# A change to a kernel

A Trainium2 kernel in raw Bass. Each change is traced through the code before it is run; then its result is given, and at the end why.

## The inputs

From the reference program:

~~~python
D_MODEL = 1024
BATCH = 1
SEQ = 256
DEPTH = 2
N_MEM = 256
EPS = 1e-6
MOBA_HEADS = 8
MOBA_HEAD_DIM = 64
MOBA_BLOCK = 256
MOBA_TOPK = 3
MOBA_Q_CHUNK = 64
A_WIDTH = MOBA_HEADS * MOBA_HEAD_DIM
POOL_WINDOWS = (2, 4, 8, 16)
POOL_GROUP = 128
POOL_WIDTH = POOL_GROUP * len(POOL_WINDOWS)
EV_IN = 3 * A_WIDTH + POOL_WIDTH
EV_MIX = A_WIDTH + POOL_WIDTH
SGU_GROUPS = 4
SGU_GROUP = 128
SGU_CHUNK = 128
SGU_WIDTH = SGU_GROUPS * SGU_GROUP
DN_HEADS = 4
DN_HEAD_DIM = 128
DN_WIDTH = DN_HEADS * DN_HEAD_DIM
DN_CONV = 4
DN_CHUNK = 64
OD_SPLITS = [2 * SGU_WIDTH, 2 * SGU_WIDTH + 3 * DN_WIDTH,
             2 * SGU_WIDTH + 4 * DN_WIDTH, 2 * SGU_WIDTH + 4 * DN_WIDTH + DN_HEADS]
OD_IN = 2 * SGU_WIDTH + 4 * DN_WIDTH + 2 * DN_HEADS
OD_MIX = SGU_WIDTH + DN_WIDTH
XATTN_HEADS = 4
XATTN_HEAD_DIM = D_MODEL // XATTN_HEADS
D_FF = 256 * ((8 * D_MODEL // 3 + 255) // 256)
FFN_CONV = 3
N_EVEN = (DEPTH + 1) // 2
N_ODD = DEPTH // 2
RET_HEADS = 4
RET_DK = 256
NSA_HD = 64
def setup_inputs(seed=0):
    out = dict(first_inputs(seed))
    for name, value in second_inputs(seed + 1).items():
        if name != "x":
            out[name + "_2"] = value
    return out
def setup_inputs(seed=0):
    import zlib
    import numpy as np
    out = dict(_drawn_inputs(seed))
    spreads = {}
    factors = {'mem_norm': 8.0,
     'norm_xattn': 8.0,
     'sgu_ln_g': 8.0,
     'sgu_ln_b': 8.0,
     'sgu_b': 6.03,
     'dn_norm_g': 6.533,
     'norm_mix_g_2': 5.153,
     'cmp_pos_k_2': 8.0,
     'cmp_pos_v_2': 8.0,
     'norm_ffn_g_2': 5.214,
     'norm_final_g_2': 5.466}
    for name, (base, spread) in spreads.items():
        noise = np.random.default_rng([zlib.crc32(name.encode()), seed]).standard_normal(out[name].shape)
        drawn = base * np.exp(spread * noise) if base else spread * noise
        out[name] = __import__('jax').numpy.asarray(drawn.astype(out[name].dtype))
    for name, factor in factors.items():
        out[name] = (out[name] * factor).astype(out[name].dtype)
    return out
~~~

## The kernel

This version passes the check below. Parts that the changes do not touch are left out, as marked.

~~~python
from contextlib import ExitStack
import math
import numpy as np
import concourse.bass as bass
from concourse import mybir
F32 = mybir.dt.float32
F32R = mybir.dt.float32r
ALU = mybir.AluOpType
ACT = mybir.ActivationFunctionType
AX = mybir.AxisListType
P = 128
SEQ = 256
# ... lines 13 to 28 left out
NSA_HEADS, NSA_GROUPS, NSA_HD = 16, 2, 64
CMP_LEN, CMP_STRIDE = 32, 16
N_CMP = (SEQ - CMP_LEN) // CMP_STRIDE + 1
BUCKETS = 32
CMP_SEEN = (P - CMP_LEN) // CMP_STRIDE + 1
CMP_SHIFT = P // CMP_STRIDE
CMP_TILES = [(0, n) for n in range(CMP_SEEN)] + [(1, n) for n in range(CMP_SHIFT)]
assert N_CMP == CMP_SHIFT + CMP_SEEN
RING = 2
UNIT = 4096
PIECE = 512
# ... lines 40 to 54 left out
def constants():
# ... lines 56 to 79 left out
    end = np.arange(N_CMP) * CMP_STRIDE + CMP_LEN - 1
# ... lines 81 to 85 left out
    bucket = np.where(dist < 0, BUCKETS, np.where(dist < 16, dist, np.minimum(large, BUCKETS - 1)))
# ... lines 87 to 120 left out
        self.full, self.empty = full, empty
# ... lines 122 to 130 left out
    def wait_full(self, eng, key):
        b, n = self.uses[key]
        eng.wait_ge(self.full[b], n + 1)
# ... lines 134 to 138 left out
        self.sem, self.names, self.marked = sem, names, 0
# ... lines 140 to 143 left out
    def after(self, name, i=0):
        return self.sem, i * len(self.names) + self.names.index(name) + 1
def build(nc, I, consts, out):
    ctx = ExitStack()
    with ctx:
        def sb(name, shape, dtype=F32):
            return ctx.enter_context(nc.sbuf_tensor(name, shape, dtype))
        def sem(name):
            return ctx.enter_context(nc.semaphore(name))
# ... lines 153 to 164 left out
        cmpbias = sb("cmpbias", [P, TT, N_CMP, NSA_HEADS])
        rel = sb("rel", [BUCKETS + 1, NSA_HEADS])
# ... lines 167 to 177 left out
        nothing = sb("nothing", [P, P + PIECE], F32R)
# ... lines 179 to 246 left out
        d_ws, d_wsT = (PT[:, j * 512:(j + 1) * 512].rearrange("p (a b) -> p a b", a=4) for j in range(2))
        bias, o = at(0, NSA_HEADS, 384)
        c_decay, o = at(o, RET_HEADS, 384)
        c_cos, o = at(o, SEQ)
        c_sin, o = at(o, SEQ)
        c_cmp, o = at(o, TT, N_CMP)
        c_fold, o = at(o, 32)
        assert o <= HIDDEN_AT
        a2 = HIDDEN_AT
        r_qT, o = at(a2, KT, SEQ)
        r_kT, o = at(o, KT, SEQ)
        r_v, o = at(o, RET_HEADS, TT, RET_DV)
        r_g, o = at(o, TT, 2048)
        R_decay, o = at(o, RET_HEADS, 384)
        assert o <= REGION, o
        n_qT, o = at(a2 + 2048, KT, SEQ)
        y_ret, _ = at(a2, TT, D)
        n_ks, o = at(o, NSA_GROUPS, SEQ)
        n_kw, o = at(o, NSA_GROUPS, SEQ)
        n_vs, o = at(o, TT, NSA_GROUPS, NSA_HD)
        n_vw, o = at(o, TT, NSA_GROUPS, NSA_HD)
        n_kc, o = at(o, NSA_GROUPS, 16)
        n_vc, o = at(o, 2, NSA_GROUPS, P)
        n_pc, o = at(o, TT, NSA_HEADS, 32)
        n_pcT, o = at(o, 4, SEQ)
        n_gate, o = at(o, TT, 48)
        n_w2, o = at(o, 2, 2, NSA_HD)
        n_hT, o = at(o, 2, 2, 32)
        n_s, o = at(o, 2, 2 * NSA_HEADS)
        assert o <= REGION, o
        parts = hidden[:, :, :, :].rearrange("p a b c -> p (a b c)")[:, 0:32 * SEQ].rearrange("p (k n) -> p k n", n=SEQ)
        rt_lo, rt_hi = parts[:, 0:16, :], parts[:, 16:32, :]
        n_x = [E[:, 2 + j, :].rearrange("p (l c) -> p l c", l=16) for j in range(2)]
        n_hid = [E[:, j, 0:256] for j in range(2)]
        g_hi, g_lo = f_hi, f_lo
        assert a2 <= HIDDEN_AT
        o = HIDDEN_AT + 2 * FF_TILES * SEQ
        g_s = []
        for _ in range(2):
            v, o = at(o, 2, SEQ)
            g_s.append(v)
        d_sq = d_mixT
# ... lines 289 to 294 stand in the diff
        bank = [ctx.enter_context(nc.psum_tensor(f"bank{b}", [P, 512], F32)) for b in range(8)]
        full = [sem(f"bank_full{b}") for b in range(8)]
        empty = [sem(f"bank_empty{b}") for b in range(8)]
        landed = [[sem(f"half{j}_landed{s}") for j in range(2)] for s in range(RING)]
        unit_read = sem("unit_read")
        w_hi_ready = sem("w_hi_ready")
        w_lo_ready = sem("w_lo_ready")
        piece_started = sem("piece_started")
        rt_hi_ready = sem("rt_hi_ready")
        mixed_hi_ready = sem("mixed_hi_ready")
        mem_split = sem("mem_split")
        x_hi_ready = sem("x_hi_ready")
        ident_loaded = sem("ident_loaded")
        first_rows = sem("first_rows")
        nothing_ready = sem("nothing_ready")
        first_quarter = sem("first_quarter")
        final_square = sem("final_square")
        out_done = sem("out_done")
        gained = sem("gained")
        x_second = sem("x_second")
        row_loads = sem("row_loads")
        table_loads = sem("table_loads")
        x_loads = sem("x_loads")
        mem_loads = sem("mem_loads")
        const_loads = sem("const_loads")
        params_loaded = sem("params_loaded")
# ... lines 321 to 326 stand in the diff
        ms_ready = sem("mean_square_ready")
        rstd_ready = sem("rstd_ready")
        xn_ready = sem("xn_ready")
        xs_ready = sem("xs_ready")
        ff_scaled = sem("ff_scaled")
        vec_ready = sem("vec_ready")
        zero_ready = sem("zero_ready")
        max_ready = sem("max_ready")
        exp_ready = sem("exp_ready")
        p_ready = sem("p_ready")
        ff_in = sem("ff_in")
        ff_conv = sem("ff_conv")
        ff_act = sem("ff_act")
        ff_h = sem("ff_h")
        sgu = sem("sgu_rstd")
        sgu_stats = sem("sgu_stats")
        dn_act = sem("dn_act_steps")
        dn_dve = sem("dn_dve_steps")
        dn_pool = sem("dn_pool_steps")
        rotated = sem("rotated")
        gn_var = sem("gn_variance")
        gn_rstd = sem("gn_rstd")
        gn_out = sem("gn_out")
        nsa_dve = sem("nsa_dve_steps")
        nsa_act = sem("nsa_act_steps")
        stored = sem("stored")
        units = []
        BY_COLUMN_HALVES = {f"{L}up{j}" for L in range(4) for j in range(FF_UNITS)}
        def unit(lst, name, halves):
            lst.append((name, [half if isinstance(half, list) else [half] for half in halves]))
        def column_half(s, j):
            return ring[:, s, j * 2048:(j + 1) * 2048].rearrange("p (k n) -> p k n", k=KT)
        def cols(lst, name, w, c0, width, by_columns=False):
            v = lambda s: ring[:, s, 0:KT * width].rearrange("p (k n) -> p k n", k=KT)
            src = w[:, c0:c0 + width].rearrange("(k p) n -> p k n", p=P)
            if by_columns:
                BY_COLUMN_HALVES.add(name)
                unit(lst, name, [(lambda s, j=j: column_half(s, j), src[:, :, j * 256:(j + 1) * 256]) for j in range(2)])
                return
            unit(lst, name, [(lambda s, a=a: v(s)[:, a:a + 4, :], src[:, a:a + 4, :]) for a in (0, 4)])
        def rows(lst, name, w, r0, nk):
# ... lines 368 to 397 left out
        for i in range(2):
# ... lines 399 to 416 left out
            BY_COLUMN_HALVES.add(f"{L}kk")
# ... lines 418 to 529 left out
        B = Banks(full, empty)
# ... lines 531 to 541 left out
        xs_table = xs[0:NSA_HEADS, 0, 0:3 * P]
        scratch = nc.dram_tensor("distance_table", (P, NSA_HEADS, 3 * P), F32, kind="Internal").ap()
# ... lines 544 to 552 left out
        def causal_block1():
            return [Pair(("A", m), m, m, n_exp=m, bias=(c_causal, c_causal), gates=None,
# ... lines 555 to 557 left out
                         half=m % 2, first=True, last=True, o_key=("AO", m // 2), o_first=m % 2 == 0, o_last=m % 2 == 1,
# ... lines 559 to 565 left out
        def nsa_heads(i):
            out = []
            gates = n_gate.rearrange("p t (a g) -> p a t g", g=3)
            for m in range(NSA_HEADS // 2):
                for b, (kk, vv) in enumerate(((n_ks, n_vs), (n_kw, n_vw))):
                    g, n = m // 4, 2 * m + b
                    out.append(Pair(("N", i, n), 12 + 16 * i + n, n, n_exp=4 + 16 * i + n,
# ... lines 573 to 576 left out
                                    half=m % 2, first=b == 0, last=b == 1, o_key=("NO", i, m // 2),
# ... lines 578 to 582 left out
        def _(pe):
# ... lines 584 to 608 left out
            def split_channel_major(name, x_hi, x_lo, key=None, second_half=None, before_last=None):
                b0 = 2 * (index[name] % 2)
                for p in range(PIECES):
# ... lines 612 to 616 left out
                    if open_bank and name in AFTER_NORM:
                        mm(bank[b][:, :], nothing[:, 0:P], nothing[:, P:P + PIECE], start=True, stop=False)
# ... lines 619 to 754 left out
            def heads(hs, first=0, behind=None):
                n = len(hs)
                for step in range(first, n + 3):
# ... lines 758 to 761 left out
                    if step == first and behind:
# ... lines 763 to 783 left out
            def values(pair):
# ... lines 785 to 788 left out
                first = kw["first"]
# ... lines 790 to 792 left out
                if kw["extra"] is not None:
                    a = 2 * kw["extra"]
                    mm(bank[b][:, c:c + SEQ], n_vc[:, a % 4 // 2, a // 8, :], n_pcT[:, a // 4, :], start=True, stop=False)
                    first = False
                for par in range(2):
                    B.wait_emptied(pe, (pair.key, "T", par))
                for j in range(2):
                    for par in range(2):
                        pt = turned[:, pair.pt0 + par, :]
                        m = mm(bank[b][HALVES[par], c + j * P:c + SEQ], kw["v"](par, j), pt[:, SEQ * j:SEQ * j + SEQ - j * P],
                               start=first and j == 0, stop=kw["last"] and j == 1)
# ... lines 804 to 849 left out
            for _ in range(WARM):
                mm(bank[0][:, :], nothing[:, 0:P], nothing[:, P:P + PIECE], start=True, stop=True)
# ... lines 852 to 866 left out
                m.then_inc(full[2], 1)
            def cross(L):
                pe.wait_ge(mem_split, L + 1)
                channel_major(f"{L}xkv0", (mem_hi, mem_lo))
                turn_h(f"{L}x", 0)
                channel_major(f"{L}xkv1", (mem_hi, mem_lo))
                turn_h(f"{L}x", 1)
                for j in range(2, 4):
                    token_major(f"{L}xkv{j}", (mem_hi, mem_lo))
                spread_rstd(f"{L}x")
                channel_major(f"{L}xq0", x_parts, key=f"{L}x")
                def early_scores():
                    for n in ("xkv0", "xkv1", "xq0"):
                        for q in range(2):
                            B.wait_emptied(pe, (f"{L}{n}", q))
                    for hd in cross_heads(L)[:2]:
                        scores_cross(hd)
                channel_major(f"{L}xq1", x_parts, second_half=early_scores)
                heads_cross(L, cross_heads(L))
                key = f"{L}f"
                token_major(f"{L}xo0", x_parts, made=lambda k: ("XO", L, k // 2))
                token_major(f"{L}xo1", x_parts, after=lambda: turn_h(key, 0))
            def ffn(L, h_hi, h_lo):
                key = f"{L}f"
                channel_major(f"{L}up0", x_parts, key=key, second_half=lambda: turn_h(key, 1),
                              before_last=lambda: spread_rstd(key))
                for j in range(1, FF_UNITS):
                    channel_major(f"{L}up{j}", x_parts)
                def ready(u):
                    pe.wait_ge(ff_h, L * FF_UNITS + min(2 * (u + 1), FF_UNITS))
                def first_half():
                    if L < 3:
                        turn_h(f"{L + 1}m", 0)
                rows_projection(f"{L}down", DOWN_UNITS, h_hi, h_lo, FF_TILES, ready, first_half)
            B.wait_emptied(pe, ("vec", 0))
            channel_major("eq", x_parts, key="0m", second_half=turn_x)
            spread_rstd("0m")
            channel_major("ek", x_parts)
            token_major("ev", x_parts, after=turn_rows)
            turn_memory()
            pe.wait_ge(zero_ready, 1)
            pe.wait_ge(table_loads, 48)
# ... lines 909 to 918 stand in the diff
                    B.wait_emptied(pe, ("eq", q))
                    B.wait_emptied(pe, ("ek", q))
                for pair in causal_block1()[:EARLY]:
                    scores(pair)
            token_major("ep", x_parts, after=early_heads)
            for t in range(TT):
                B.wait_emptied(pe, ("ev", "t", t))
            def pooled():
                for t in range(TT):
                    B.wait_emptied(pe, ("ep", "t", t))
                pe.wait_ge(const_loads, CONST_LOADS * 16)
                for g in range(4):
                    if g % 2 == 0:
                        B.take(pe, ("pooled", g // 2), 2 + g // 2)
                    for s in range(TT):
                        m = mm(bank[2 + g // 2][:, (g % 2) * SEQ:(g % 2 + 1) * SEQ], e_p[:, s, g * P:(g + 1) * P], c_pool[:, g, s, :],
                               start=s == 0, stop=s == 1)
                    if g % 2:
                        m.then_inc(full[2 + g // 2], 1)
            heads(causal_block1(), first=EARLY, behind=pooled)
            for q in range(2):
                B.wait_emptied(pe, ("pooled", q))
                B.take(pe, ("poolout", q), 2 + q)
                for g in (2 * q, 2 * q + 1):
                    m = mm(bank[2 + q][:, (g % 2) * SEQ:(g % 2 + 1) * SEQ], e_poolw[:, g, :], e_pooled[:, g, :], start=True, stop=True)
                m.then_inc(full[2 + q], 1)
            token_major("0mix0", x_parts, made=lambda k: ("AO", k // 2) if k < 4 else ("poolout", k // 2 - 2))
            token_major("0mix1", x_parts)
            cross(0)
            ffn(0, f_hi, f_lo)
            def token_major_heads(n, c0, b0):
                for t in range(TT):
                    B.take(pe, (n, t), b0 + t)
                    for a in range(4):
                        m = tr(bank[b0 + t][:, a * P:(a + 1) * P], d_cv[:, c0 + a, t * P:(t + 1) * P], ident[:, :])
                    m.then_inc(full[b0 + t], 1)
            def key_products(n, c0, b0):
                for t in range(TT):
                    B.take(pe, (n, t), b0 + t)
                    for a in range(4):
                        m = mm(bank[b0 + t][:, a * P:(a + 1) * P], d_cv[:, 4 + a, t * P:(t + 1) * P],
                               d_cv[:, c0 + a, t * P:(t + 1) * P], start=True, stop=True)
# ... lines 961 to 1115 left out
            for i in range(2):
# ... lines 1117 to 1183 left out
                def compressed():
# ... lines 1185 to 1191 left out
                    for g in range(2):
                        for c in range(2):
                            m = mm(bank[5][0:N_CMP, g * NSA_HD:(g + 1) * NSA_HD], n_hT[:, 1, c, g * N_CMP:(g + 1) * N_CMP], n_w2[:, 1, c, :],
                                   start=c == 0, stop=c == 1)
                    m.then_inc(full[5], 1)
                def compressed_scores():
# ... lines 1198 to 1203 left out
                    for t in range(TT):
                        for m_ in range(NSA_HEADS // 2):
                            for par in range(2):
                                at_ = (t * 8 + m_) * N_CMP
                                m = mm(bank[6 + par][:, at_:at_ + N_CMP], n_qT[HALVES[par], m_, t * P:(t + 1) * P],
                                       n_kc[HALVES[par], m_ // 4, 0:N_CMP], start=True, stop=True)
# ... lines 1210 to 1233 left out
                heads(nsa_heads(i), first=EARLY)
# ... lines 1235 to 1249 left out
        def _(sp):
# ... lines 1251 to 1261 left out
            def load_table():
                for j, name in enumerate(("bucket", "bucket_rev")):
                    c = CONST[name][0]
                    sp.dma_start(onehot[j][0:BUCKETS + 1, :], consts[0:BUCKETS + 1, c:c + 512]).then_inc(table_loads, 16)
                sp.dma_start(rel[0:BUCKETS, :], I["rel_bias_2"]).then_inc(table_loads, 16)
# ... lines 1267 to 1302 left out
        def _(pool):
# ... lines 1304 to 1307 left out
            nc.gpsimd.memset(rel[BUCKETS:BUCKETS + 1, :], -FAR).then_inc(zero_ready, 1)
# ... lines 1309 to 1319 left out
            def remainders(*names, first=0, end=None):
                for name in names:
                    for p in range(first, end or pieces(name)):
                        pool.wait_ge(w_hi_ready, first_piece[name] + (p + 1))
                        src, view = piece_of(name, index[name] % RING, p)
                        tt(view(w_lo), src, view(w_hi), ALU.subtract).then_inc(w_lo_ready, 1)
# ... lines 1326 to 1337 left out
            for q in range(2):
                m = tt(mem_lo[:, 4 * q:4 * q + 4, :], memT[:, 4 * q:4 * q + 4, :], mem_hi[:, 4 * q:4 * q + 4, :], ALU.subtract)
# ... lines 1340 to 1353 left out
            ts(mv[:, 0:2, 1], mv[:, 0:2, 1], EPS, None, ALU.add)
            pool.drain()
            tt(mv[:, 0:2, 1], mv[:, 0:2, 1], half[:, 0:2], ALU.pow).then_inc(*sgu_pool.mark("rstd"))
            remainders("odg", first=HELD - 1)
# ... lines 1358 to 1375 left out
            for t in range(TT):
                pool.wait_ge(*DA.after(f"osq{t}"))
                w = np.s_[:, 22, 4 * t:4 * t + 4]
                ts(small[w], small[w], 1.0 / P, EPS, ALU.mult, ALU.add)
                pool.drain()
                tt(small[w], small[w], half[:, 0:4], ALU.pow).then_inc(*DP.mark(f"orstd{t}"))
            remainders("1mix0", first=HELD)
# ... lines 1383 to 1386 left out
            for i in range(2):
# ... lines 1388 to 1398 left out
                for a, following in enumerate((f"{L}gr1", f"{L}gr2", f"{L}gr3", f"{L}ma0")):
# ... lines 1400 to 1402 left out
                    remainders(following, first=HELD - 1)
# ... lines 1404 to 1412 left out
        def _(act):
            A = nc.scalar.activation
            def copy(o, i_, **kw):
                return A(o, i_, ACT.Copy, **kw)
            def round_weights(name, first=0, end=None, read=None):
# ... lines 1418 to 1421 left out
                for p in range(first, end or pieces(name)):
# ... lines 1423 to 1433 left out
                    copy(view(w_hi), src).then_inc(w_hi_ready, 1)
            def mixed_high(*name):
                for t in range(TT):
                    for q in range(2):
                        B.wait_full(act, (*name, t, q))
                        copy(x_hi[:, 4 * q:4 * q + 4, t * P:(t + 1) * P],
                             bank[4 + 2 * t + q][:, :].rearrange("p (a b) -> p a b", a=4)).then_inc(mixed_hi_ready, 1)
            def high_x(key, ks):
                z, g = NORMS.index(key), gains(key)
                for k in ks:
                    half_key, src = turned_bank(key, k)
                    B.wait_full(act, half_key)
                    copy(x_hi[:, k, :], src, scale=g(k)).then_inc(x_hi_ready, 1)
            def high_mix(L, ks):
                for k in ks:
                    B.wait_full(act, ("mixT2", L, k))
                    copy(x_hi[:, k, :], bank[4 + k % 4][:, 0:SEQ]).then_inc(mixed_hi_ready, 1)
# ... lines 1451 to 1458 left out
            def heads(hs, first=0):
                n = len(hs)
                for step in range(n + 2):
                    if first <= step - 1 < n:
# ... lines 1463 to 1472 left out
            def probabilities(pair):
                for par in range(2):
                    B.wait_full(act, (pair.key, "T", par))
                    copy(turned[:, pair.pt0 + par, :], bank[6 * par][:, 0:384]).then_inc(empty[6 * par], 1)
# ... lines 1477 to 1492 left out
            def probabilities_cross(hd):
                B.wait_full(act, (hd.key, "T"))
                b = B.uses[(hd.key, "T")][0]
                copy(turned_cross[:, hd.at % 2, :], bank[b][:, :]).then_inc(empty[b], 1)
            def evacuate(key, dst, **kw):
                b = B.uses[key][0]
                B.wait_full(act, key)
                n = int(np.prod(dst.shape[1:]))
                src = bank[b][:, 0:n]
                if len(dst.shape) == 3:
                    src = src.rearrange("p (a b) -> p a b", a=dst.shape[1])
                f = kw.pop("func", ACT.Copy)
                A(dst, src, f, **kw).then_inc(empty[b], 1)
            def row_loads_of(name):
                r0, count = ROWS[name]
                src, done = vector_rows(I[name]), 0
                while done < count:
                    r = r0 + done
                    k = min(count - done, P - r % P)
                    yield i_rows[r % P:r % P + k, r // P, :], src[done:done + k, :]
                    done += k
            later_rows = [load for name in ROWS if name != "norm_mix" for load in row_loads_of(name)]
            assert len(later_rows) == ROW_LOADS
            (dst, src), = row_loads_of("norm_mix")
            act.dma_start(dst, src).then_inc(first_rows, 16)
            act.wait_ge(ident_loaded, 16)
            copy(PT[:, 0:1], ident[:, 0:1])
            round_weights("eq", 0, 1)
            B.wait_emptied(act, ("vec", 0))
            high_x("0m", (0, 1))
            round_weights("eq", 1, 2)
            high_x("0m", (2, 3))
            round_weights("eq", 2, 5)
            high_x("0m", (4, 5, 6, 7))
            round_weights("eq", 5)
            for p in range(PIECES):
                round_weights("ek", p, p + 1)
                for dst, src in later_rows[2 * p:2 * p + 2]:
                    act.dma_start(dst, src).then_inc(row_loads, 16)
            round_weights("ev")
            B.wait_full(act, "table")
            copy(xs_table, bank[4][0:NSA_HEADS, 0:3 * P]).then_inc(empty[4], 1)
            B.wait_emptied(act, "table")
# ... lines 1536 to 1546 stand in the diff
            heads(causal_block1(), first=EARLY)
            for j in range(2):
                round_weights(f"0mix{j}")
            def cross(L):
                round_weights(f"{L}xkv0")
                for j in range(2):
                    round_weights(f"{L}xkv{j + 1}")
                    high_x(f"{L}x", range(4 * j, 4 * j + 4))
                    for q in range(2):
                        evacuate((f"{L}xkv{j}", q), x_kT[:, 4 * j + 2 * q:4 * j + 2 * q + 2, :])
                for j in range(2):
                    round_weights(f"{L}xkv3" if j == 0 else f"{L}xq0")
                    for t in range(TT):
                        evacuate((f"{L}xkv{j + 2}", "t", t), x_v[:, t, j * 512:(j + 1) * 512])
                round_weights(f"{L}xq1")
                heads_cross(cross_heads(L))
                for j in range(2):
                    round_weights(f"{L}xo{j}")
            def ffn_conv(L):
                first_unit(f"{L}up0", f"{L}f")
                r0 = ROWS["ffn_conv"][0] + L * 3 * 2 * FF_TILES + 2 * 2 * FF_TILES
                def last_tap(j, q):
                    n = L * FF_UNITS + j
                    key = (f"{L}up{j}", q)
                    b = B.uses[key][0]
                    act.wait_ge(ff_scaled, 2 * n + q + 1)
                    if q == 0 and n >= 2:
                        act.wait_ge(ff_h, n - 1)
                    for c in range(2):
                        row = r0 + q * FF_TILES + 2 * j + c
                        m = copy(f_y[j % 2][:, 2 * q + c, :], bank[b][:, c * SEQ:(c + 1) * SEQ], scale=vecs[:, row:row + 1])
                    m.then_inc(ff_in, 1)
                def silu(j):
                    act.wait_ge(ff_conv, L * FF_UNITS + j + 1)
                    A(bank[4 + j % 2][:, :], f_y[j % 2][:, 0:2, :].rearrange("p a b -> p (a b)"), ACT.Silu).then_inc(ff_act, 1)
                for j in range(FF_UNITS):
                    following = f"{L}up{j + 1}" if j + 1 < FF_UNITS else f"{L}down0"
                    if j == 0:
                        round_weights(following, 0, HELD)
                        last_tap(j, 0)
                        last_tap(j, 1)
                        round_weights(following, HELD, HELD + 1)
# ... lines 1589 to 1602 left out
            def load_block2(part):
# ... lines 1604 to 1610 left out
                elif part <= BIAS_LOADS:
                    n, a = (part - 1) // 4, (part - 1) % 4 * 4
                    src = bass.AP(scratch.tensor, (255, 127, 255)[n] + a * 3 * P, [[NSA_HEADS * 3 * P - 1, P], [3 * P, 4], [1, P]])
# ... lines 1614 to 1621 left out
            def last_tap(j):
                act.wait_ge(*DV.after(f"scaled{j}"))
                for c in range(4 * j, 4 * j + 4):
                    b = B.uses[(("odq", "odk", "odv")[j], c % 4 // 2)][0]
                    m = copy(d_cv[:, c, :], bank[b][:, c % 2 * SEQ:(c % 2 + 1) * SEQ], scale=vecs[:, r_conv + c:r_conv + c + 1])
# ... lines 1627 to 1659 left out
            copy(small[:, 6:8, :].rearrange("p a b -> p (a b)"), bank[5][:, 0:16])
# ... lines 1661 to 1688 left out
            def high_dmix(ks):
                for k in ks:
                    B.wait_full(act, ("dmixT", k))
                    b = B.uses[("dmixT", k)][0]
                    copy(x_hi[:, k, :], bank[b][:, 0:SEQ]).then_inc(mixed_hi_ready, 1)
# ... lines 1694 to 1713 left out
            for i in range(2):
# ... lines 1715 to 1723 left out
                def retention_high(a):
                    for t in range(TT):
                        B.wait_full(act, ("rT", L, a, t))
                        copy(rt_hi[:, 4 * a:4 * a + 4, t * P:(t + 1) * P],
# ... lines 1728 to 1757 left out
                def hidden_copy(j):
                    B.wait_full(act, ("hid", L, j))
                    copy(n_hid[j], bank[6][:, 0:256]).then_inc(empty[6], 1)
# ... lines 1761 to 1768 left out
                act.wait_ge(zero_ready, i + 2)
                B.wait_full(act, ("kc", L))
                for par in range(2):
                    for g in range(2):
                        m = copy(n_kc[HALVES[par], g, 0:N_CMP], bank[4][0:NSA_HD, g * N_CMP:(g + 1) * N_CMP])
                m.then_inc(empty[4], 1)
                B.wait_full(act, ("vc", L))
                for r in range(4):
                    m = copy(n_vc[32 * r:32 * r + N_CMP, r // 2, :, r % 2 * 64:r % 2 * 64 + 64], bank[5][0:N_CMP, 0:P].rearrange("p (a b) -> p a b", a=2))
# ... lines 1778 to 1785 left out
                A(n_pc[:, :, :, 0:N_CMP].rearrange("p t a n -> p (t a) n"), n_pc[:, :, :, 0:N_CMP].rearrange("p t a n -> p (t a) n"),
                  ACT.Exp).then_inc(*NA.mark("exp"))
                round_weights(f"{L}mb1", 0, HELD - 1)
                for t in range(TT):
                    b = B.uses[(f"{L}vv", "t", t)][0]
                    B.wait_full(act, (f"{L}vv", "t", t))
                    for c0, dst in ((0, n_vs), (P, n_vw)):
                        copy(dst[:, t, :, :], bank[b][:, c0:c0 + P].rearrange("p (a b) -> p a b", a=2), scale=rstd[:, t:t + 1])
# ... lines 1794 to 1801 left out
                heads(nsa_heads(i), first=EARLY)
# ... lines 1803 to 1835 left out
            for t in range(TT):
                copy(xs[:, t, 0:512], xs[:, t, 0:512], scale=rstd[:, t:t + 1]).then_inc(out_done, 1)
# ... lines 1838 to 1841 left out
        def _(dve):
# ... lines 1843 to 1848 left out
            def mean_square(src, dst):
# ... lines 1850 to 1858 left out
                stt(dst, h_mv[:, :, 1], EPS, dst, ALU.add, ALU.add).then_inc(ms_ready, 1)
            def add_half(key, n):
                for t, k in enumerate(before_norm(key)[n]):
# ... lines 1862 to 1864 left out
                    tt(v, bank[b][:, :], v, ALU.add).then_inc(empty[b], 1)
            def low_x(key, ks):
                z, g = NORMS.index(key), gains(key)
                for k in ks:
                    half_key, src = turned_bank(key, k)
                    dve.wait_ge(x_hi_ready, KT * z + k + 1)
                    stt(x_lo[:, k, :], src, g(k), x_hi[:, k, :], ALU.mult, ALU.subtract).then_inc(empty[4 + k % 4], 1)
# ... lines 1872 to 1882 left out
            def whole_x():
                for q in range(4):
                    v = np.s_[:, 2 * q:2 * q + 2, :]
                    m = tt(xnT[v], x_hi[v], x_lo[v], ALU.add)
                m.then_inc(xn_ready, 1)
            def evacuate_split(key, where):
# ... lines 1889 to 1894 left out
                tt(lo, src, hi, ALU.subtract).then_inc(empty[b], 1)
            def split_memory():
# ... lines 1897 to 1900 left out
                for q in range(2):
                    m = tt(mem_lo[:, 4 * q:4 * q + 4, :], memT[:, 4 * q:4 * q + 4, :], mem_hi[:, 4 * q:4 * q + 4, :], ALU.subtract)
                m.then_inc(mem_split, 1)
            def evacuate_turned(*name, i=0):
                for t in range(TT):
                    for q in range(2):
# ... lines 1907 to 1909 left out
                        tt(x_lo[v], bank[4 + 2 * t + q][:, :].rearrange("p (a b) -> p a b", a=4), x_hi[v],
                           ALU.subtract).then_inc(empty[4 + 2 * t + q], 1)
            def finish():
                dve.wait_ge(gain_loads, 32)
                halves_ = [np.s_[:, t, n * 512:(n + 1) * 512] for n in range(2) for t in range(TT)]
                def add_last(n):
                    for t in range(TT):
# ... lines 1917 to 1919 left out
                        tt(h[v], bank[b][:, :], h[v], ALU.add).then_inc(empty[b], 1)
# ... lines 1921 to 1930 left out
                tt(ms[:, :], ms[:, :], h_mv[:, :, 1], ALU.add)
                drain()
                ts(ms[:, :], ms[:, :], 0.5, EPS, ALU.mult, ALU.add)
                drain()
                dve.wait_ge(final_square, 1)
                tt(ms[:, :], ms[:, :], ms2[:, :], ALU.add).then_inc(ms_ready, 1)
# ... lines 1937 to 1948 left out
            def maxima(pair):
                for par in range(2):
                    r, b = pair.e0 + par, pair.s_banks[par]
                    B.wait_full(dve, (pair.key, "S", par))
                    for t, lo, hi in ((0, 0, P), (1, P, 384)):
                        m = nc.vector.tensor_tensor_reduce(E[:, r, lo:hi], bank[b][:, lo:hi], pair.kw["bias"][par][:, lo:hi], -1.0, 3e38,
                                                           ALU.add, ALU.min, nmax[:, r, t:t + 1])
# ... lines 1956 to 1980 left out
            def scale_cross(hd):
                r = hd.at % 4
                B.wait_emptied(dve, (hd.key, "S"))
                nc.vector.reciprocal(coef[:, r, :], sums[:, r, :])
                drain()
                for t in range(TT):
                    m = ts(E[:, r, t * SEQ:(t + 1) * SEQ], E[:, r, t * SEQ:(t + 1) * SEQ], coef[:, r, t:t + 1], None, ALU.mult)
                m.then_inc(p_ready, 1)
            def evacuate(key, dst):
                b = B.uses[key][0]
                B.wait_full(dve, key)
                src = bank[b][:, 0:int(np.prod(dst.shape[1:]))]
                if len(dst.shape) == 3:
                    src = src.rearrange("p (a b) -> p a b", a=dst.shape[1])
                nc.vector.tensor_copy(dst, src).then_inc(empty[b], 1)
            nc.vector.memset(nothing[:, :].bitcast(F32), 0.0).then_inc(nothing_ready, 1)
            nc.vector.memset(cmpbias[:, 0, CMP_SEEN:N_CMP, :].rearrange("p b c -> p (b c)"), -FAR)
            B.wait_full(dve, ("vec", 0))
            def evacuate_scaled(key, dst, scale=1.0):
                b = B.uses[key][0]
                B.wait_full(dve, key)
                stt(dst, bank[b][:, :].rearrange("p (a b) -> p a b", a=2), scale, two(R_b[:, :]), ALU.mult, ALU.mult).then_inc(empty[b], 1)
            nc.vector.tensor_copy(vecs[:, 0:EARLY_ROWS], bank[3][:, 0:EARLY_ROWS]).then_inc(empty[3], 1)
            drain()
            low_x("0m", range(KT))
            dve.wait_ge(x_loads, 16)
            dve.wait_ge(x_second, 16)
            mean_square(h, ms[:, :])
            spread_rstd("0m")
            for q in range(2):
                evacuate_scaled(("eq", q), e_qT[:, 2 * q:2 * q + 2, :], A_DIM ** -0.5)
            dve.wait_ge(mem_loads, 16)
            mean_square(i_mem, ms2[:, :])
            dve.wait_ge(rstd_ready, RMS.index("mem") + 1)
            for t in range(TT):
                ts(xs[:, t, :], i_mem[:, t, :], rstd2[:, t:t + 1], None, ALU.mult).then_inc(xs_ready, 1)
            for q in range(2):
                evacuate_scaled(("ek", q), e_kT[:, 2 * q:2 * q + 2, :])
            B.wait_full(dve, ("vec", 1))
            nc.vector.tensor_copy(vecs[:, EARLY_ROWS:N_ROWS], bank[2][:, EARLY_ROWS:N_ROWS]).then_inc(empty[2], 1)
            drain()
# ... lines 2022 to 2027 stand in the diff
                ts(e_v[:, t, :], bank[b][:, :], rstd[:, t:t + 1], None, ALU.mult).then_inc(empty[b], 1)
            r0 = ROWS["mem_norm"][0]
            for t in range(TT):
                for q in range(2):
                    B.wait_full(dve, ("mem", "xT", t, q))
# ... lines 2033 to 2038 stand in the diff
                maxima(pair)
            scale(early[0])
            for t in range(TT):
                B.wait_full(dve, ("ep", "t", t))
                b = B.uses[("ep", "t", t)][0]
                ts(e_p[:, t, :], bank[b][:, :], rstd[:, t:t + 1], None, ALU.mult).then_inc(empty[b], 1)
            third = causal_block1()[EARLY]
            maxima(third)
            scale(early[1])
            for q in range(2):
                evacuate(("pooled", q), e_pooled[:, 2 * q:2 * q + 2, :])
            def store_mixed(hd):
                if hd.kw["o_last"]:
                    q = hd.kw["o_key"][-1]
                    evacuate_split(hd.kw["o_key"], np.s_[:, 2 * q:2 * q + 2, :])
            heads(causal_block1(), store_mixed, made=EARLY + 1)
            for q in range(2):
                B.wait_full(dve, ("poolout", q))
                b = B.uses[("poolout", q)][0]
                r0 = ROWS["pool_scale"][0] + 2 * q
                tt(mixT[:, 4 + 2 * q:6 + 2 * q, :], bank[b][:, :].rearrange("p (a b) -> p a b", a=2),
                   spread(vecs[:, r0:r0 + 2], SEQ), ALU.mult)
                drain()
                v = np.s_[:, 4 + 2 * q:6 + 2 * q, :]
                nc.vector.tensor_copy(x_hi[v], mixT[v])
                drain()
                tt(x_lo[v], mixT[v], x_hi[v], ALU.subtract).then_inc(empty[b], 1)
            def cross(L):
                key = f"{L}x"
                add_half(key, 0)
                add_half(key, 1)
                low_x(key, range(4))
                drain()
                mean_square(h, ms[:, :])
                low_x(key, range(4, KT))
                spread_rstd(key)
                for j in range(2):
                    for q in range(2):
                        evacuate_scaled((f"{L}xq{j}", q), x_qT[:, 4 * j + 2 * q:4 * j + 2 * q + 2, :], X_DIM ** -0.5)
                    if j == 0:
                        for hd in cross_heads(L)[:2]:
# ... lines 2080 to 2088 left out
            def scale_wide(name, cs):
# ... lines 2090 to 2095 left out
                for c in cs:
                    b = B.uses[(name, c)][0]
                    m = tt(bank[b][:, 0:SEQ], bank[b][:, 0:SEQ], E[:, c, 0:SEQ], ALU.add)
                m.then_inc(ff_scaled, 1)
            def split_hidden(v, hi, lo, j):
# ... lines 2101 to 2103 left out
                tt(lo[:, 2 * j:2 * j + 2, :], v, hi[:, 2 * j:2 * j + 2, :], ALU.subtract).then_inc(ff_h, 1)
            def ffn_conv(L):
# ... lines 2106 to 2108 left out
                def earlier_taps(j, q):
                    b, y = B.uses[(f"{L}up{j}", q)][0], f_y[j % 2]
                    dve.wait_ge(ff_in, 2 * (L * FF_UNITS + j) + q + 1)
                    for tap in (1, 0):
# ... lines 2113 to 2115 left out
                        for c in range(2):
                            row = r0 + tap * 2 * FF_TILES + q * FF_TILES + 2 * j + c
                            m = stt(y[:, 2 * q + c, late:], bank[b][:, c * SEQ:(c + 1) * SEQ - late], vecs[:, row:row + 1],
                                    y[:, 2 * q + c, late:], ALU.mult, ALU.add)
# ... lines 2120 to 2142 left out
            def convolution(j):
# ... lines 2144 to 2151 left out
                for tap in range(DN_CONV - 2, -1, -1):
                    late = DN_CONV - 1 - tap
                    for c in range(4 * j, 4 * j + 4):
                        b = B.uses[(("odq", "odk", "odv")[j], c % 4 // 2)][0]
                        m = stt(d_cv[:, c, late:], bank[b][:, c % 2 * SEQ:(c % 2 + 1) * SEQ - late], tap_weight(tap, c),
                                d_cv[:, c, late:], ALU.mult, ALU.add)
# ... lines 2158 to 2166 left out
            for t in range(TT):
                m = stt(small[:, 0, 4 * t:4 * t + 4], bank[4][:, 8 * t + 4:8 * t + 8], rstd[:, t:t + 1], dn_row[:, 0, :], ALU.mult, ALU.add)
# ... lines 2169 to 2178 left out
            stt(small[:, 4, :], small[:, 0, :], 0.0, small[:, 3, :], ALU.max, ALU.add)
# ... lines 2180 to 2183 left out
            ts(small[:, 20:22, :].rearrange("p a b -> p (a b)"), bank[4][:, 0:16], EPS, None, ALU.add).then_inc(empty[4], 1)
# ... lines 2185 to 2188 left out
            tt(S(12), S(6), S(11), ALU.subtract)
            stt(S(13), S(6), math.log(P ** -0.5), S(10), ALU.add, ALU.add)
            tt(S(14), S(6), S(11), ALU.add)
            tt(S(17), S(7), S(6), ALU.subtract)
# ... lines 2193 to 2196 left out
            tt(S(17), S(17), S(11), ALU.add)
# ... lines 2198 to 2209 left out
            shift(d_A, "rowa", c_dmask, ALU.add, "shift_a")
# ... lines 2211 to 2218 left out
            shift(d_QK, "rowb", c_dmask_t, ALU.subtract, "shift_b")
# ... lines 2220 to 2227 left out
            for t in range(TT):
                ts(d_zv[:, t, :], d_zv[:, t, :], mv[:, t, 0:1], mv[:, t, 1:2], ALU.subtract, ALU.mult)
            for v, op in ((d_lng, ALU.mult), (d_lnb, ALU.add)):
# ... lines 2231 to 2248 left out
            for t in range(TT):
                w = np.s_[:, 4 * t:4 * t + 4, :]
                B.wait_full(dve, ("X", 0, t))
                tt(d_U[w], eye, bank[4 + t][:, :].rearrange("p (a b) -> p a b", a=4), ALU.subtract).then_inc(empty[4 + t], 1)
                tt(d_T[w], eye, d_B[w], ALU.subtract).then_inc(*DV.mark(f"T0{t}"))
# ... lines 2254 to 2261 left out
            def low_dmix(ks):
                for k in ks:
                    b = B.uses[("dmixT", k)][0]
                    dve.wait_ge(mixed_hi_ready, k + 1)
                    tt(x_lo[:, k, :], bank[b][:, 0:SEQ], x_hi[:, k, :], ALU.subtract).then_inc(empty[b], 1)
# ... lines 2267 to 2269 left out
            for t in range(TT):
                B.wait_full(dve, ("sgu", t))
                for g in range(SGU_G):
                    m = stt(xs[:, t, g * P:(g + 1) * P], bank[6 + t][:, g * P:(g + 1) * P], vecs[:, b0 + g:b0 + g + 1],
                            d_zu[:, t, g * P:(g + 1) * P], ALU.add, ALU.mult)
                m.then_inc(empty[6 + t], 1)
            drain()
            for v in range(1, 6):
                for t in range(TT):
                    for n, dst, b in (("YT", d_U, t), ("Y", d_T, 6 + t))[0:1 if v == 5 else 2]:
                        B.wait_full(dve, (n, v, t))
                        w = dst[:, 4 * t:4 * t + 4, :]
                        tt(w, w, bank[b][:, :].rearrange("p (a b) -> p a b", a=4), ALU.subtract).then_inc(empty[b], 1)
# ... lines 2283 to 2297 left out
            for c in range(1, 4):
# ... lines 2299 to 2302 left out
                tt(d_vn[lo:hi, e, :], d_u[lo:hi, 4 * t:4 * t + 4, :].rearrange("p a b -> p (a b)"), bank[4][lo:hi, :],
                   ALU.subtract).then_inc(empty[4], 1)
                if c < 3:
                    B.wait_full(dve, ("kv", c))
                    for a in range(4):
                        m = stt(d_state[:, a, :], d_state[:, a, :], small[:, 8 + e, 4 * t + a:4 * t + a + 1], bank[7][:, a * P:(a + 1) * P],
                                ALU.mult, ALU.add)
# ... lines 2310 to 2316 left out
                tt(o, bank[6][lo:hi, :], o, ALU.add).then_inc(empty[6], 1)
# ... lines 2318 to 2336 left out
            for i in range(2):
# ... lines 2338 to 2340 left out
                for r in range(8):
# ... lines 2342 to 2353 left out
                    tt(dst[:, 0, :], xc[:, 0, :], xsn[:, 1, :], ALU.subtract)
                    tt(dst[:, 1, :], xc[:, 1, :], xsn[:, 0, :], ALU.add).then_inc(rotated, 1)
# ... lines 2356 to 2369 left out
                def retention_low(a):
                    for t in range(TT):
# ... lines 2372 to 2374 left out
                        tt(rt_lo[where], bank[4 + t][:, :].rearrange("p (a b) -> p a b", a=4), rt_hi[where],
                           ALU.subtract).then_inc(empty[4 + t], 1)
                for a in range(RET_HEADS):
# ... lines 2378 to 2385 left out
                    ts(mv[:, 2 * a:2 * a + 2, 1], mv[:, 2 * a:2 * a + 2, 1], GN_EPS, None, ALU.add).then_inc(gn_var, 1)
                    dve.wait_ge(gn_rstd, i * RET_HEADS + a + 1)
                    for t, r, b, o in tiles:
                        if a >= 2:
                            B.wait_emptied(dve, ("rT", L, a - 2, t))
                        ts(o, bank[b][:, :], mv[:, r, 0:1], mv[:, r, 1:2], ALU.subtract, ALU.mult).then_inc(empty[b], 1)
# ... lines 2392 to 2401 left out
                m.then_inc(zero_ready, 1)
# ... lines 2403 to 2411 left out
                for j in range(2):
                    for g in range(NSA_GROUPS):
                        src = bank[b][64 * g:64 * g + 64, j * SEQ:(j + 1) * SEQ].rearrange("p (a l u) -> p u l a", a=16, u=2)
                        r_ = R_b[64 * g:64 * g + 64, :].rearrange("p (a l u) -> p u l a", a=16, u=2)
                        for par in range(2):
                            for late in range(2):
                                m = tt(n_x[j][64 * par:64 * par + 64, 8 * late:8 * late + 8, g * N_CMP:(g + 1) * N_CMP],
                                       src[:, par, :, late:late + N_CMP], r_[:, par, :, late:late + N_CMP], ALU.mult)
                m.then_inc(empty[b], 1)
                drain()
                for j, n in enumerate(("cmp_pos_k_2", "cmp_pos_v_2")):
                    r0 = ROWS[n][0]
                    pos = vecs[:, i * 16 + r0:i * 16 + r0 + 16]
                    tt(n_x[j][:, :, 0:2 * N_CMP], n_x[j][:, :, 0:2 * N_CMP], spread(pos, 2 * N_CMP), ALU.add)
                    m = nc.vector.memset(n_x[j][:, :, 2 * N_CMP:32], 0.0)
# ... lines 2427 to 2439 left out
                pc = n_pc[:, :, :, 0:N_CMP]
                for par in range(2):
                    B.wait_full(dve, ("cs", L, par))
                    for t in range(TT):
                        B_t = cmpbias[:, t, :, par::2].rearrange("p n a -> p a n")
                        s = bank[6 + par][:, t * 120:(t + 1) * 120].rearrange("p (a n) -> p a n", a=8)
                        m = tt(pc[:, t, par::2, :], s, B_t, ALU.add)
# ... lines 2447 to 2451 left out
                tt(flat, flat, spread(n_s[:, 0, :], N_CMP), ALU.subtract).then_inc(*ND.mark("cz"))
                dve.wait_ge(*NA.after("exp", i))
                for t in range(TT):
                    tt(pc[:, t], pc[:, t], c_cmp[:, t:t + 1, :].broadcast_to([P, NSA_HEADS, N_CMP]), ALU.mult)
                drain()
                nc.vector.tensor_reduce(n_s[:, 0, :], flat, AX.X, ALU.add)
# ... lines 2458 to 2466 left out
                tt(flat, flat, spread(n_s[:, 0, :], N_CMP), ALU.mult).then_inc(*ND.mark("pc"))
                dve.wait_ge(bias_loads, BIAS_LOADS * 16)
                heads(nsa_heads(i), store_mixed)
                def low_mix(n):
                    for k in range(4 * n, 4 * n + 4):
                        dve.wait_ge(mixed_hi_ready, 8 + 8 * i + k + 1)
                        tt(x_lo[:, k, :], bank[4 + k % 4][:, 0:SEQ], x_hi[:, k, :], ALU.subtract).then_inc(empty[4 + k % 4], 1)
                for n in range(2):
# ... lines 2475 to 2482 left out
                    for t in range(TT):
                        b = B.uses[(f"{L}onsa{n}", "t", t)][0]
                        tt(xs[:, t, n * 512:(n + 1) * 512], bank[b][:, :], y_ret[:, t, n * 512:(n + 1) * 512],
                           ALU.add).then_inc(empty[b], 1)
# ... lines 2487 to 2489 left out
                for j in range(FF_UNITS):
                    if f"{L}up{j}" in WIDE:
# ... lines 2492 to 2503 left out
                        for c in range(2):
                            tt(g_lo[:, 2 * j + c, :], products[c][:, 0:SEQ], g_hi[:, 2 * j + c, :],
                               ALU.subtract).then_inc(empty[B.uses[(f"{L}up{j}", 2 + c)][0]], 1)
# ... lines 2507 to 2520 left out
                    tt(g_lo[:, 2 * j:2 * j + 2, :], v, g_hi[:, 2 * j:2 * j + 2, :], ALU.subtract).then_inc(empty[b], 1)
# ... lines 2522 to 2551 left out
~~~

## The check

Each version is built for the chip and then run in the instruction-level simulator with its race detector on. The run must end, and the outputs must be finite and agree with the reference within bounds. A version can fail by a data race, a semaphore race, a deadlock, NaN or inf, wrong values, a read of memory that it has not written, or a refusal by the build. The simulator fills memory that was never written with NaN and refuses most reads of bytes that still belong to an earlier tile.

## Change 1, to the kernel above

~~~diff
--- before.py
+++ after.py
@@ -289,6 +289,8 @@
         d_vn = d_cv[:, 8:12, :].rearrange("p a b -> p (a b)").rearrange("p (e n) -> p e n", e=2)
         d_wT, d_u = d_B, d_T
         onehot = [E[:, 0, :], E[:, 1, :]]
+        onehot_r = nothing[0:BUCKETS + 1, 0:512]
+        rel_r = nothing[0:BUCKETS + 1, 512:512 + 2 * NSA_HEADS]
         gain_row = xnT[:, 0:4, :].rearrange("p a b -> p (a b)")
         turned = PT[:, :].rearrange("p (a n) -> p a n", n=384)
         turned_cross = PT[:, 0:1024].rearrange("p (a n) -> p a n", n=512)
@@ -321,6 +323,7 @@
         bias_loads = sem("bias_loads")
         gain_loads = sem("gain_loads")
         table_saved = sem("table_saved")
+        table_split = sem("table_split")
         block2_loads = sem("block2_loads")
         layer_loads = sem("layer_loads")
         h_done = sem("h_done")
@@ -909,10 +912,10 @@
             B.take(pe, "table", 4)
             mm(bank[4][0:NSA_HEADS, :], rel[:, :], onehot[1][0:BUCKETS + 1, :], start=True, stop=True).then_inc(full[4], 1)
             B.take(pe, "cmpbias", 5)
+            pe.wait_ge(table_split, 1)
             for c, (t, n) in enumerate(CMP_TILES):
                 x = 256 + t * P - (CMP_STRIDE * n + CMP_LEN - 1)
-                m = mm(bank[5][:, c * NSA_HEADS:(c + 1) * NSA_HEADS],
-                       onehot[0][0:BUCKETS + 1, x:x + P], rel[:, :], start=True, stop=True)
+                m = mm(bank[5][:, c * 2 * NSA_HEADS:(c + 1) * 2 * NSA_HEADS], onehot_r[:, x:x + P], rel_r, start=True, stop=True)
             m.then_inc(full[5], 1)
             def early_heads():
                 for q in range(2):
@@ -1536,11 +1539,6 @@
             act.dma_start(scratch.rearrange("q a x -> a q x"),
                           xs_table.unsqueeze(1).broadcast_to([NSA_HEADS, P, 3 * P])).then_inc(table_saved, 16)
             round_weights("ep", 0, HELD)
-            B.wait_full(act, "cmpbias")
-            first = CMP_SEEN * NSA_HEADS
-            copy(cmpbias[:, 0, 0:CMP_SEEN, :].rearrange("p b c -> p (b c)"), bank[5][:, 0:first])
-            copy(cmpbias[:, 1, 0:CMP_SHIFT, :].rearrange("p b c -> p (b c)"), bank[5][:, first:len(CMP_TILES) * NSA_HEADS])
-            copy(cmpbias[:, 1, CMP_SHIFT:N_CMP, :].rearrange("p b c -> p (b c)"), bank[5][:, 0:first]).then_inc(empty[5], 1)
             round_weights("ep", HELD)
             for pair in causal_block1()[:EARLY]:
                 exps(pair)
@@ -2022,6 +2020,12 @@
             r0 = ROWS["final_norm"][0]
             r1 = ROWS["norm_mix_g_2"][0]
             tt(g_both[:, :], vecs[:, r0:r0 + KT], vecs[:, r1:r1 + KT], ALU.mult)
+            dve.wait_ge(table_loads, 48)
+            dve.wait_ge(zero_ready, 1)
+            nc.vector.tensor_copy(onehot_r, onehot[0][0:BUCKETS + 1, :])
+            nc.vector.tensor_copy(rel_r[:, 0:NSA_HEADS], rel[:, :])
+            drain()
+            tt(rel_r[:, NSA_HEADS:2 * NSA_HEADS], rel[:, :], rel_r[:, 0:NSA_HEADS], ALU.subtract).then_inc(table_split, 1)
             for t in range(TT):
                 B.wait_full(dve, ("ev", "t", t))
                 b = B.uses[("ev", "t", t)][0]
@@ -2033,6 +2037,17 @@
                     b = 4 + 2 * t + q
                     tt(memT[:, 4 * q:4 * q + 4, t * P:(t + 1) * P], bank[b][:, :].rearrange("p (a b) -> p a b", a=4),
                        spread(vecs[:, r0 + 4 * q:r0 + 4 * q + 4], P), ALU.mult).then_inc(empty[b], 1)
+            B.wait_full(dve, "cmpbias")
+            parts_of = bank[5][:, 0:len(CMP_TILES) * 2 * NSA_HEADS].rearrange("p (b s c) -> p b s c", s=2, c=NSA_HEADS)
+            places = [(cmpbias[:, 0, 0:CMP_SEEN, :], parts_of[:, 0:CMP_SEEN]),
+                      (cmpbias[:, 1, 0:CMP_SHIFT, :], parts_of[:, CMP_SEEN:]),
+                      (cmpbias[:, 1, CMP_SHIFT:N_CMP, :], parts_of[:, 0:CMP_SEEN])]
+            for dst, src in places:
+                nc.vector.tensor_copy(dst, src[:, :, 0, :])
+            drain()
+            for dst, src in places:
+                m = tt(dst, dst, src[:, :, 1, :], ALU.add)
+            m.then_inc(empty[5], 1)
             dve.wait_ge(const_loads, CONST_LOADS * 16)
             early = causal_block1()[:EARLY]
             for pair in early:
~~~

### Trace

1. The hunks, in order.
 - Views `onehot_r = nothing[0:33, 0:512]` and `rel_r = nothing[0:33, 512:544]`, placed over the F32R tensor `nothing`.
 - New semaphore `table_split`.
 - PE: wait `table_split >= 1`; 15 matmuls into bank 5, now 32 columns each, with both operands F32R.
 - ACT: the wait on "cmpbias", three copies out of bank 5 and the increment of `empty[5]` go.
 - DVE: waits on `table_loads` and `zero_ready`, two copies and one subtraction into `nothing`, then the increment.
 - DVE: after the memory evacuation, three copies and three additions from bank 5 into `cmpbias`, with the increment of `empty[5]`.

2. Shapes. `nothing` is [128, 128+512], so 640 columns, and `rel_r` ends at 544. `BUCKETS + 1` is 33 partitions, starting at 0. `CMP_SEEN` = (128-32)//16+1 = 7 and `CMP_SHIFT` = 8, so there are 15 tiles. Tile c writes columns 32c to 32c+31: c=0 gives 0..31, c=7 gives 224..255, c=14 gives 448..479. That fits the 512 fp32 columns of bank 5. The lowest x is 256-(16*6+31) = 129 and ends at 257. For t=1, n=0, x = 256+128-31 = 353 and ends at 481. Both lie inside 512.

3. Accumulation bits in bank 5. Each tile is one matmul with `start=True, stop=True`. A later start clears bits and no data, and nothing accumulates, so the 15 results stand side by side.

4. Splitting the table. Does the high part plus the remainder reproduce `rel`? `nc.vector.tensor_copy(rel_r[:, 0:16], rel[:, :])` rounds to F32R, then `drain()`, then `rel - rel_r` goes into columns 16..31. The one-hot is exact. The product gives high and low parts for each tile, and DVE adds them. The view "p (b s c)" with s=2, c=16 spans 480 = 15*2*16, matching the layout.

5. Are the sources there? DVE waits `table_loads >= 48`, that is three loads of 16: two one-hots and `rel[0:32]`. Row 32 of `rel` comes from the Pool memset with `zero_ready`. Both waits precede the first read. `E` rows 0 and 1 are overwritten by `maxima` only later on DVE, after scores that PE issues behind the "table" matmul reading `onehot[1]`. The DVE read of `onehot[0]` is earlier on its own queue, with the `drain()` behind the two copies between it and `maxima`.

6. Does a cycle arise? PE takes bank 4 and bank 5 after `turn_memory`, then waits for `table_split`. DVE raises it before evacuating "ev" and the memory banks, so it does not depend on that wait. DVE later waits for "cmpbias" full after emptying the memory banks 4 to 7, which PE's take of bank 5 needs. The order is split, memory emptied, cmpbias matmuls, DVE reads, `empty[5]`. The place where SP calls `load_table` is left out; PE already waited for 48 at this point, but DVE now needs it earlier, and no printed line makes SP depend on the later DVE work.

7. The moved evacuation. `cmpbias[:, 0, 7:15]` keeps its `-FAR` memset; the three places cover [0, 0:7], [1, 0:8], [1, 8:15]. Copies, `drain()`, then additions in place with only one PSUM input each. The increment rides on the last addition, on DVE's strict FIFO. The reader `B_t = cmpbias[...]` is DVE also, far later and behind explicit DVE drains, such as the one in `scale`. ACT's following `exps` takes its data from DVE-produced `E`, so nothing printed rested on the removed ACT wait.

8. Writes into `nothing` against earlier PE reads. The warm loop, `mm(bank[0][:, :], nothing[:, 0:P], nothing[:, P:P + PIECE], ...)`, and any opening matmul of "eq" precede "ek" on PE. The Trainium skill says matmuls complete in program order. DVE has waited for "ek" full before writing, so those reads are finished. No unordered pair appears there.

9. Who reads `nothing` afterwards? The line in `split_channel_major` is `if open_bank and name in AFTER_NORM:` with `mm(bank[b][:, :], nothing[:, 0:P], nothing[:, P:P + PIECE], start=True, stop=False)`. It opens an accumulation group with a product that must be zero, which is why DVE cleared all 640 columns at the start. The definition of `AFTER_NORM` is left out. Its name, and the keyed call `channel_major(f"{L}up0", x_parts, key=key, ...)`, point to projections following later norms, all after this point on PE.

10. Is the product still zero? No printed line clears `nothing` again. The stationary operand is now one-hot columns 0..127. The tile formula puts distance zero at x=256, and `np.where(dist < 0, BUCKETS, ...)` sends negative distances to row 32, so each of these columns has its 1 in row 32. The moving operand is columns 128..639. Columns 128..255 are negative distances too, so bank columns 0..127 get 1.0. Moving columns 512..527 hold the high part of `rel`, whose row 32 is `-FAR`, so bank columns 384..399 get about `-FAR`. Columns 544..639 remain zero. The skill says a matmul without the first flag adds where the bit is set, and the opening matmul set the bits over the whole bank.

11. Could a later start erase this? The continuing matmuls are in omitted lines. `stop=False` and the name `open_bank` state that the group continues from this one, so the offsets stay in the projection. A bank half then carries +1 on tokens 0..127 of its first tile and a huge negative on tokens 128..143 of its second, in every output channel.

12. What the check would see. Any opened up-projection passes the offsets to the convolution and SiLU. The size of `FAR` is left out; a very large one could overflow in a product, a moderate one stays finite. The +1 offsets alone already displace the values.

13. Forecast. Ordering, slots and operand shapes hold. The fault is the reuse of the zero operand as table storage while later opening matmuls still read it as zeros. It is met on every schedule, provided `AFTER_NORM` names a projection behind the table. The likely first symptom is wrong finite values, with overflow to inf or NaN second.

Verdict before the run: it gives wrong values (chance of passing: 6 in 100).

### Result

The version produced NaN or inf.

~~~text
NonfiniteError: bank6 has 1740 nonfinite elements, 2.655029296875%
~~~

## Trying a fix

Steps 9 to 12 of the trace found this fault: `onehot_r` and `rel_r` stay in `nothing`, so an opening product adds +1 and about `-FAR` to projections. The 1740 nonfinite elements are 2.655% of the 128 x 512 of bank6, likely where `-FAR` overflowed downstream. The zeros must return before `empty[5]`.

~~~diff
--- before.py
+++ after.py
@@ -2043,4 +2043,5 @@
                       (cmpbias[:, 1, 0:CMP_SHIFT, :], parts_of[:, CMP_SEEN:]),
                       (cmpbias[:, 1, CMP_SHIFT:N_CMP, :], parts_of[:, 0:CMP_SEEN])]
+            nc.vector.memset(nothing[0:BUCKETS + 1, :].bitcast(F32), 0.0)
             for dst, src in places:
                 nc.vector.tensor_copy(dst, src[:, :, 0, :])
~~~

The memset follows DVE's wait for "cmpbias", so all 15 matmuls have read the table. It precedes the last addition that raises `empty[5]`, and PE passes later bank waits before the projections of `cross(0)`. The memset covers all 33 written partitions and all 640 columns. A remaining risk is a second source of nonfinite values behind the first, such as the rounding of `-FAR`, or an opening product earlier than the printed calls suggest. Both look unlikely. Chance of passing: 88 in 100.

The patched version passed the check.

The run bears out that the table left in `nothing` did the harm, and the repair was not run on a chip. It does not show where the overflow arose. The patch cures the fault and gives up no part of the change, only one more DVE memset. "The zeros must return before `empty[5]`" is too strict: any DVE increment ordered after the memset that PE awaits before the next opening product would do. No printed call between the table matmuls and `cross(0)` is a `channel_major`, but the bodies of several helpers are left out, so that no opening product falls between rests partly on those lines.

## Why change 1 failed

For names in `AFTER_NORM`, an opening product with `start=True, stop=False` lays the value on which the group then accumulates, so the product of both slices of `nothing` that it reads has to be zero. The rule comes from the code. Before the change, DVE's one memset at the start protected these lines, since nothing printed wrote the tensor again. A chip computes the same product, so it would be harmed.

The trace in hindsight. Steps 9 to 11 reached the cause; the forecast of the symptom went wrong in step 13. Step 12 rightly leaves both outcomes open, since the size of `FAR` is left out, but step 13 then ranked finite wrong values first without following the large term.

The printed lines gave reason to weigh the other outcome. The mask in row 32 enters an opened projection whole, with no softmax maximum subtracted first. From there it is multiplied by rstd and keys, or passes into the feed-forward and later squares. Overflow therefore deserved at least as much weight as wrong finite values, though the printed lines cannot decide between them without the size of `FAR`.

Step 10 also passes over moving columns 528 to 543, the remainder of `rel`; in row 32 they hold only the rounding error of `-FAR`. The patched version keeps every wait and increment of the change and passed, which agrees with the ordering that steps 6 and 7 found.

To carry over. When a change stores data in a buffer kept as zeros, list every later read that relies on the zeros and compute what it now yields. If a mask constant enters unscaled into a projection, follow it downstream and weigh overflow beside wrong finite values.
